# A change to a kernel

A Trainium2 kernel in Tile for eight cores. Each change is traced through the code before it is run; then its result is given, and at the end why.

## The inputs

From the reference program:

~~~python
D_MODEL = 1024
BATCH = 1
SEQ = 512
DEPTH = 2
GRID_W = 64
CTX_LEN = 256
N_MIXERS = 2
N_MLA = (DEPTH + 1) // 2
N_HYENA = DEPTH // 2
MLA_HEADS = 16
QK_NOPE = 64
QK_ROPE = 32
QK_DIM = QK_NOPE + QK_ROPE
V_HEAD = 64
Q_LORA = 512
KV_LORA = 256
ROPE_THETA = 10000.0
Q_BLOCK = 128
HY_BANDS = 16
HY_POS_DIM = 1 + 2 * HY_BANDS
HY_FILTER_HIDDEN = 64
HY_DECAY_SLOW = math.log(100.0) / 1.5
HY_DECAY_FAST = math.log(100.0) / 0.3
HY_FILTER_INIT = 0.02
D_FF = 2816
EPS = 1e-6
F32 = jnp.float32
kernel_name = 'hybrid_mla_hyena_prefix_dit'
~~~

## The kernel

This version passes the check below. Parts that the changes do not touch are left out, as marked.

~~~python
import math
import ml_dtypes
import numpy as np
import concourse.bass as bass
from concourse import mybir
BF = mybir.dt.bfloat16
HF = mybir.dt.float16
F32 = mybir.dt.float32
I32 = mybir.dt.int32
ACT = mybir.ActivationFunctionType
ALU = mybir.AluOpType
AX = mybir.AxisListType
GROUP = [list(range(8))]
RANKS = ("core_a", "core_b", "hbm")
L = 512
FF = 352
EPS = 1e-6
SCALE = 1.0 / math.sqrt(96.0)
def input_shard_spec():
    return {
        "x": (None, RANKS, None),
        "ctx": (None, RANKS, None),
# ... lines 23 to 32 left out
def _bf(a):
    return np.ascontiguousarray(np.asarray(a, dtype=np.float32).astype(ml_dtypes.bfloat16))
def _f32(a):
    return np.ascontiguousarray(np.asarray(a, dtype=np.float32))
def _rope_table(copies, scale=1.0):
    rows = L // 64
    row = np.repeat(np.arange(rows, dtype=np.float32), 64)
    col = np.tile(np.arange(64, dtype=np.float32), rows)
    half = 16
    inv = (10000.0 ** (-np.arange(0, half, 2, dtype=np.float32) / half)).astype(np.float32)
    ar, ac = row[:, None] * inv, col[:, None] * inv
    ang = np.concatenate([ar, ar, ac, ac], axis=-1)
    sign = np.where(np.arange(32) % 16 < 8, -1.0, 1.0)[:, None]
    cs = [np.cos(ang).T * scale] * copies + [np.sin(ang).T * sign * scale] * copies
    return _f32(np.concatenate(cs, axis=0))
def _pos_features():
    t = np.linspace(0.0, 1.0, L, dtype=np.float32)
    w = (2.0 * math.pi * np.arange(L, dtype=np.float32) / L).astype(np.float32)
    f = np.linspace(1e-4, 15, 16, dtype=np.float32)
    z = np.concatenate([t[:, None], np.cos(w[:, None] * f), -np.sin(w[:, None] * f)], axis=-1)
    return t, _f32(z.T)
def kernel(tc, ins, outs):
    nc = tc.nc
    pid = nc.partition_id()
    V, S, T, G, D = nc.vector, nc.scalar, nc.tensor, nc.gpsimd, nc.sync
# ... lines 58 to 70 left out
    with contextlib.ExitStack() as st:
        wp = st.enter_context(tc.sbuf_pool(name="wp", bufs=1))
        wk = st.enter_context(tc.sbuf_pool(name="wk", bufs=1))
        ps1 = tc.psum_pool(name="ps1", bufs=1)
        cur = {"p": ps1.__enter__(), "b": 3}
        ET = mybir.EngineType
        st.enter_context(tc.manual_schedule(engines={ET.PE, ET.Activation, ET.DVE, ET.Pool}))
        def sb(shape, dt, name, tag=None, bufs=None, pool=None):
            return (pool or wk).tile(list(shape), dt, name=name, tag=tag or name, bufs=bufs)
        def pt(shape, name, dt=F32, tag="b", bufs=None):
            bufs = bufs or cur["b"]
            return cur["p"].tile(list(shape), dt, name=name, tag=tag, bufs=bufs)
        def gate(load, after):
            tc.add_manual_dep(load.ins, after.ins.name,
                              mybir.DependencyInfo(mybir.DependencyClass.Sync, mybir.DependencyReason.DATA),
                              reason="load phase")
# ... lines 87 to 97 left out
        S.dma_start(out=xc[0:64, :], in_=ins["x"][0])
        S.dma_start(out=xc[64:96, :], in_=ins["ctx"][0])
        ident = sb([128, 128], BF, "ident", pool=wp)
        G.dma_start(out=ident[:], in_=id_d[:])
        rows2 = sb([118, 128], BF, "rows2", pool=wp)
        G.dma_start(out=rows2[0:96, :], in_=ins["mod_b"][:, :].rearrange("d (m p) -> (d m) p", p=128))
        G.dma_start(out=rows2[96:112, :], in_=ins["norm_mix_g"][:, :].rearrange("d (m p) -> (d m) p", p=128))
        G.dma_start(out=rows2[112:116, :], in_=ins["mla_g_q"][0].rearrange("(m p) -> m p", p=128))
        G.dma_start(out=rows2[116:118, :], in_=ins["mla_g_kv"][0].rearrange("(m p) -> m p", p=128))
        identh = sb([128, 128], HF, "identh", pool=wp)
        rows4 = sb([32, 128], BF, "rows4", pool=wp)
# ... lines 109 to 114 left out
        wuq = sb([128, 4, 192], BF, "wuq", pool=wp)
        def loads_dkv(after, k):
            gate(D.dma_start(out=wdkv[:, k:k + 4, :], in_=ins["mla_w_dkv"][0].rearrange("(k p) n -> p k n", p=128)[:, k:k + 4, :]), after)
        def loads_latent(after):
            def ld(o, i, q=D):
                gate(q.dma_start(out=o, in_=i), after)
            ld(wdq[:, 0:4, :], ins["mla_w_dq"][0].rearrange("(k p) n -> p k n", p=128)[:, 0:4, :])
            ld(wdq[:, 4:8, :], ins["mla_w_dq"][0].rearrange("(k p) n -> p k n", p=128)[:, 4:8, :])
            ld(ropek[64:128, :], rope_d[:, bass.ds(pid * 64, 64)])
            ld(wuk[:], ins["mla_w_uk"][0].rearrange("(k p) n -> p k n", p=128))
            ld(wuv[:], ins["mla_w_uv"][0].rearrange("(k p) n -> p k n", p=128))
        def loads_q(after):
            gate(D.dma_start(out=wuq[:], in_=ins["mla_w_uq"][0].rearrange("(k p) n -> p k n", p=128)), after)
            gate(D.dma_start(out=rope[:], in_=ropeq_d[:]), after)
        def loads_mwb(after):
            for hh in range(2):
                gate(D.dma_start(out=mwb[:, 2048 * hh:2048 * hh + 2048], in_=modw[0, :, 2048 + 2048 * hh:4096 + 2048 * hh]), after)
        mwb = sb([128, 4096], BF, "mwb", pool=wp)
        wo = sb([128, 8, 1024], BF, "wo", pool=wp)
        rows1 = sb([64, 128], BF, "rows1", pool=wp)
# ... lines 135 to 141 left out
        fw1b = sb([66, 64], BF, "fw1b", pool=wp)
        fcol = sb([64, 4], BF, "fcol", pool=wp)
        zf = sb([66, L], BF, "zf", pool=wp)
        fw2b = sb([64, 64], BF, "fw2b", pool=wp)
        fw3b = sb([64, 2, 128], BF, "fw3b", pool=wp)
        def load_ffn(l, after):
            src = ins["ffn_w_up"][l].rearrange("(k p) n -> p k n", p=128)
            for hh in range(2):
                for ag in range(2):
                    gate(D.dma_start(out=wup[l][:, 4 * hh:4 * hh + 4, FF * ag:FF * ag + FF],
                                     in_=src[:, 4 * hh:4 * hh + 4, bass.ds(pid * FF + 2816 * ag, FF)]), after)
            gate(D.dma_start(out=wdn[l][:, 0:2, :], in_=ins["ffn_w_down"][l, 0:256].rearrange("(k p) n -> p k n", p=128)), after)
            gate(D.dma_start(out=wdn[l][0:96, 2, :], in_=ins["ffn_w_down"][l, 256:352]), after)
        def loads_attention(after):
            def ld(o, i):
                gate(D.dma_start(out=o, in_=i), after)
# ... lines 158 to 162 left out
            for hh in range(2):
                for ag in range(2):
                    big.append((wup[0][:, 4 * hh:4 * hh + 4, FF * ag:FF * ag + FF],
                                src[:, 4 * hh:4 * hh + 4, bass.ds(pid * FF + 2816 * ag, FF)]))
            big.append((wdn[0][:, 0:2, :], ins["ffn_w_down"][0, 0:256].rearrange("(k p) n -> p k n", p=128)))
            big.append((wdn[0][0:96, 2, :], ins["ffn_w_down"][0, 256:352]))
            cw, cb = ins["ffn_conv_w"], ins["ffn_conv_b"]
            for ag in range(2):
                base = pid * FF + ag * 2816
                for l in range(2):
                    small.append((rows1[12 * ag + 6 * l:12 * ag + 6 * l + 6, :], cw[l, :, bass.ds(base, 256)].rearrange("t (j p) -> t j p", p=128)))
                small.append((rows1[24 + 6 * ag:30 + 6 * ag, 0:96], cw[:, :, bass.ds(base + 256, 96)]))
                small.append((rows1[36 + 4 * ag:40 + 4 * ag, :], cb[:, bass.ds(base, 256)].rearrange("l (j p) -> l j p", p=128)))
                small.append((rows1[44 + 2 * ag:46 + 2 * ag, 0:96], cb[:, bass.ds(base + 256, 96)]))
            small.append((rows1[48:57, :], ins["hy_conv_w"][0].rearrange("t (g c) -> t g c", g=3)[:, :, bass.ds(pid * 128, 128)]))
            small.append((rows1[57:60, :], ins["hy_b_in"][0].rearrange("(g c) -> g c", g=3)[:, bass.ds(pid * 128, 128)]))
            small.append((rows1[60:63, :], ins["hy_conv_b"][0].rearrange("(g c) -> g c", g=3)[:, bass.ds(pid * 128, 128)]))
            small.append((rows1[63:64, :], ins["hy_d_bias"][:, :]))
            for i, b in enumerate(big):
                ld(*b)
# ... lines 183 to 185 left out
        def loads_pool():
            small = []
            small.append((rows4[0:16, :], ins["norm_ffn_g"][:, :].rearrange("d (m p) -> (d m) p", p=128)))
            small.append((rows4[16:24, :], ins["final_g"][:].rearrange("(m p) -> m p", p=128)))
            small.append((rows4[24:32, :], ins["hy_b_out"][0].rearrange("(m p) -> m p", p=128)))
            for o, i in ((fcol[:, 0:1], "hy_f_b1"), (fcol[:, 1:2], "hy_f_freq1"), (fcol[:, 2:3], "hy_f_b2"), (fcol[:, 3:4], "hy_f_freq2")):
                small.append((o, ins[i][0].rearrange("(p k) -> p k", k=1)))
            small.append((decb[:], ins["hy_decay"][0:1, :].to_broadcast([128, 128])))
            small.append((tv[:], tv_d[:]))
            small.append((zf[:], zf_d[:]))
            small.append((fw1b[0:33, :], ins["hy_f_w1"][0]))
            small.append((fw1b[33:66, :], ins["hy_f_w1"][0]))
            small.append((fw2b[:], ins["hy_f_w2"][0]))
            small.append((fw3b[:], ins["hy_f_w3"][0].rearrange("h (a n) -> h a n", a=2)[:, :, bass.ds(pid * 128, 128)]))
            return small
        def loads_mod1(after):
            mw1 = sb([128, 6144], BF, "mw1", pool=wp, tag="mwb")
            for hh in range(4):
                gate(D.dma_start(out=mw1[:, 1536 * hh:1536 * hh + 1536], in_=modw[1, :, 1536 * hh:1536 * hh + 1536]), after)
            late.update(mw1=mw1)
        def loads_tlk(after):
            def ld(o, i):
                gate(D.dma_start(out=o, in_=i), after)
            tlk = [sb([128, 4, L], BF, f"tlk{i}", pool=wp, tag=("mwa", "wdkv")[i]) for i in range(2)]
            for i in range(2):
                ld(tlk[i][:], cs_lk[i].rearrange("(k p) n -> p k n", p=128))
            late.update(tlk=tlk)
        late = {}
        def loads_hyena_in(after):
            def ld(o, i):
                gate(D.dma_start(out=o, in_=i), after)
            for g in range(3):
                ld(win[:, :, g, :], ins["hy_w_in"][0].rearrange("(k p) n -> p k n", p=128)[:, :, bass.ds(pid * 128 + 1024 * g, 128)])
            tkl_t = sb([128, 2, 4, L], BF, "tkl", pool=wp, tag="wdq")
            for i in range(2):
                ld(tkl_t[:, i], cs_kl[i].rearrange("(k p) n -> p k n", p=128))
            late.update(tkl=[tkl_t[:, 0], tkl_t[:, 1]])
            for hh in range(2):
                ld(wout[:, 2 * hh:2 * hh + 2, :], ins["hy_w_out"][0].rearrange("(k p) n -> p k n", p=128)[:, 2 * hh:2 * hh + 2, :])
        def loads_hyena(after, after2):
            for hh in range(2, 4):
                gate(D.dma_start(out=wout[:, 2 * hh:2 * hh + 2, :],
                                 in_=ins["hy_w_out"][0].rearrange("(k p) n -> p k n", p=128)[:, 2 * hh:2 * hh + 2, :]), after)
            load_ffn(1, after2)
        def copy_(eng, o, i):
            return eng.copy(o, i) if eng is S else eng.tensor_copy(o, i)
        ones = sb([128, 128], BF, "ones", pool=wp)
        V.memset(ones[:], 1.0)
        onesm = sb([128, 128], BF, "onesm", pool=wp)
        V.memset(onesm[:], 1.0 / 1024.0)
        def preload(func, ap):
            if func is ACT.Ln:
                S.preload_act_table_set("natural_log_exp_and_others")
            else:
                S.activation(warm[:, 0:1], ap, func, scale=0.0, bias=1.0)
        def rsqrt(ms_ps, n_, w, name):
            x = sb([128, w], F32, name + "x", tag="rsx", bufs=2)
            S.activation(x[0:n_, :], ms_ps, ACT.Ln, bias=epst[0:n_, :])
            y = sb([128, w], F32, name + "y", tag="rsy", bufs=2)
            S.activation(y[0:n_, :], x[0:n_, :], ACT.Exp, scale=-0.5)
            return y
        def bc_tok(v, k, t):
            return v.unsqueeze(1).to_broadcast([128, k, t])
        def bc_feat(v, k, t):
            return v.unsqueeze(2).to_broadcast([128, k, t])
        def transpose_rows(rows, nrows, name, eng, **pk):
            p = pt([128, nrows], name + "p", BF, **(pk or dict(tag="m", bufs=1)))
            T.transpose(p[:], rows[:], ident[0:nrows, 0:nrows])
            o = sb([128, nrows], F32, name)
            copy_(eng, o[:], p[:])
            return o
        def heat(n_, b=False):
            if cur["b"] == 3 and not b:
                p = pt([128, 2, 512], "heat", tag="w", bufs=2)[:, 0, :]
            else:
                p = pt([128, 512], "heat")[:]
            for _ in range(n_):
                T.matmul(p.rearrange("p (a b) -> p a b", a=4), lhsT=ones[:], rhs=ones[:].unsqueeze(1).to_broadcast([128, 4, 128]),
                         start=True, stop=True)
        def open_cc(outs_, n_):
            ctx = tc.collective(replica_groups=GROUP, shared_outs=outs_, sems=n_)
            return ctx, ctx.__enter__()
        def send(cc, i, dst, src, **pat):
            inc = cc.remote_dma_broadcast_einops(dst, src, remote_sem=cc.sems[i], **pat)
            cc.wait_inc(cc.sems[i], inc, acquire=[dst])
# ... lines 271 to 296 left out
        sq = sb([128, 8, 96], BF, "sq")
        S.activation(sq[:], xtp[:], ACT.Square, scale=1.0 / 32.0)
        preload(ACT.Ln, sq[0:1, 0, 0:1])
        def modmm(w, ntile, nc_, name, parts=1):
            p = pt([128, ntile, nc_], name + "p", tag="m", bufs=1)
            n_ = ntile // parts
            def mm(i):
                for m in range(n_ * i, n_ * i + n_):
                    T.matmul(p[:, m, :], lhsT=w[:, 128 * m:128 * m + 128], rhs=sc[:, 0:nc_], start=True, stop=True)
            def done():
                o = sb([128, ntile * nc_], F32, name)
                cp = V.tensor_copy(o[:], p[:].rearrange("p m c -> p (m c)"))
                return o, cp
            if parts > 1:
                return mm, done
            mm(0)
            return done()
        def mod_sum(g, n_, name):
            o = sb([128, n_], F32, name)
            V.tensor_reduce(o[:], g[:].rearrange("p r n -> p n r"), axis=AX.X, op=ALU.add)
            return o
        ma, cp = modmm(mwa, 16, 2, "ma")
# ... lines 319 to 338 left out
        hT = sb([128, 8, 96], HF, "hT")
# ... lines 340 to 351 left out
        def rot_cols(dst, src):
            d = dst.rearrange("p k (a b c) -> p k a b c", a=2, b=2)
            s = src.rearrange("p k (a b c) -> p k a b c", a=2, b=2)
            for b in range(2):
                G.tensor_copy(d[:, :, :, b, :], s[:, :, :, 1 - b, :])
# ... lines 357 to 405 left out
        qT = [sb([128, L], HF, f"qT{h}", tag="t1", bufs=5) for h in range(2)]
# ... lines 407 to 432 left out
        t1 = sb([64, L], HF, "tq1", tag="t1", bufs=5)
# ... lines 434 to 436 left out
        for h in range(2):
            S.mul(qT[h][0:64, :], qn[64 * h:64 * h + 64, :], SCALE)
            V.tensor_tensor(qT[h][64:96, :], t1[32 * h:32 * h + 32, :], t2[32 * h:32 * h + 32, :], ALU.add)
        S.copy(va[:, :, :, 0:64], vpf[:, 0:768].rearrange("p (j h d) -> p j h d", j=6, h=2))
        nm = sb([128, 2, 4], HF, "nm")
        oq = sb([128, 4, 128], HF, "oq", tag="t1", bufs=5)
        mrow, pT, opp = {}, {}, {}
        def score(h, qt):
            sp = pt([128, 2, 512], f"sp{h}{qt}", tag="w", bufs=2)
            lq = qT[h][:, 128 * qt:128 * qt + 128]
            T.matmul(sp[:, 0, :], lhsT=lq, rhs=kT[h][:, 0:512], start=True, stop=True)
            T.matmul(sp[:, 1, 0:256], lhsT=lq, rhs=kT[h][:, 512:768], start=True, stop=True)
            V.tensor_reduce(nm[:, h, qt:qt + 1], sp[:].rearrange("p a b -> p (a b)")[:, 0:768], axis=AX.X,
                            op=ALU.max, negate=True)
        def maxrow(h, qt):
            if qt == 0:
                mrow[h] = pt([1, L], f"mrow{h}", tag="m", bufs=1)
            T.matmul(mrow[h][:, 128 * qt:128 * qt + 128], lhsT=nm[:, h, qt:qt + 1], rhs=identh[:], start=True, stop=True)
            if qt == 3:
                copy_(V if h else S, qT[h][96:97, :], mrow[h][:])
        def probs(h, j):
            if j == 0:
                pT[h] = sb([128, 6, L], HF, f"pT{h}", tag="pT", bufs=2)
            stp = pt([128, L], f"st{h}{j}")
            T.matmul(stp[:], lhsT=kT[h][:, 128 * j:128 * j + 128], rhs=qT[h][:], start=True, stop=True)
            S.activation(pT[h][:, j, :], stp[:], ACT.Exp)
        def values(h):
            op = pt([128, 4, 65], f"op{h}", tag="m", bufs=1)
            for qt in range(4):
                for j in range(6):
                    T.matmul(op[:, qt, :], lhsT=pT[h][:, j, 128 * qt:128 * qt + 128], rhs=va[:, j, h, :], start=j == 0, stop=j == 5)
            rc = sb([128, 4], F32, f"rc{h}")
            V.reciprocal(rc[:], op[:, :, 64])
            V.tensor_tensor(oq[:, :, 64 * h:64 * h + 64], op[:, :, 0:64], bc_feat(rc[:], 4, 64), ALU.mult)
        def make_A(mod, base, g, name):
            A = sb([128, 8], F32, name)
            V.scalar_tensor_tensor(A[:], mod[:, base:base + 8], 1.0, g, ALU.add, ALU.mult)
            return A
        def shift_vec(mod, base, name):
            o = sb([128, 8], HF, name)
            V.tensor_copy(o[:], mod[:, base:base + 8])
            return o
        mts = ((0, 128), (128, 256), (256, 352))
        def ffn_bias(l, Bv, **pk):
            bwp = pt([128, 2, 3], f"bw{l}", **pk)
            def mm(j):
                c0, c1_ = mts[j]
                for ag in range(2):
                    for k in range(8):
                        T.matmul(bwp[0:c1_ - c0, ag, j:j + 1], lhsT=wup[l][:, k, FF * ag + c0:FF * ag + c1_], rhs=Bv[:, k:k + 1],
                                 start=k == 0, stop=k == 7)
            def finish():
                nbw, bb = sb([128, 2, 3], F32, f"nbw{l}"), sb([128, 2, 3], F32, f"bb{l}")
                for (n, j0, j1), bias in (((128, 0, 2), biasA[:, :, l, :]), ((96, 2, 3), biasB[0:96, :, l:l + 1])):
                    V.tensor_scalar(nbw[0:n, :, j0:j1], bwp[0:n, :, j0:j1], -1.0, None, ALU.mult)
                    V.tensor_tensor(bb[0:n, :, j0:j1], bwp[0:n, :, j0:j1], s3[0:n, l, :, j0:j1], ALU.mult)
                    V.tensor_tensor(bb[0:n, :, j0:j1], bb[0:n, :, j0:j1], bias, ALU.add)
                return nbw, bb
            return mm, finish
        mb_mm, mb_done = modmm(mwb, 32, 1, "mb0", 4)
        for qt in range(4):
            score(0, qt)
            mb_mm(qt)
            heat(1, True)
        mb0, cp = mb_done()
        send(cc1, 3, mgb8[:], mb0[:], repeat="R p c -> S p R c")
        loads_mod1(cp)
        loads_tlk(cp)
        for o, i in pool_loads[9:]:
            G.dma_start(out=o, in_=i)
        score(1, 0)
        heat(1, True)
        score(1, 1)
        for qt in range(4):
            maxrow(0, qt)
        score(1, 2)
        probs(0, 0)
        probs(0, 1)
        score(1, 3)
        for j in range(2, 6):
            probs(0, j)
        for qt in range(4):
            maxrow(1, qt)
        v1 = transpose_rows(rows1, 64, "v1", V, tag="w", bufs=2)
        v4 = transpose_rows(rows4, 32, "v4", V, tag="w", bufs=2)
        dgf = sb([96, 2, 3, 96], HF, "dgf")
        dgh = sb([128, 2, 3, 128], HF, "dgh")
        dgd = sb([128, 128], HF, "dgd")
        G.tensor_scalar(dgd[:], identh[:], v1[:, 63:64], None, ALU.mult)
        for t in range(3):
            for l in range(2):
                G.tensor_scalar(dgf[:, l, t, :], identh[0:96, 0:96], v1[0:96, 30 + 3 * l + t:31 + 3 * l + t], None, ALU.mult)
            for g in range(2):
                G.tensor_scalar(dgh[:, g, t, :], identh[:], v1[:, 48 + 3 * t + g:49 + 3 * t + g], None, ALU.mult)
        probs(1, 0)
        probs(1, 1)
        probs(1, 2)
        gffn = [v4[:, 8 * l:8 + 8 * l] for l in range(2)]
        gfin = v4[:, 16:24]
        bout = v4[:, 24:32]
        mod0 = sb([128, 48], F32, "mod0")
        V.tensor_tensor(mod0[:, 16:48], mod_sum(mgb8, 32, "mgbs")[:], v2[:, 16:48], ALU.add)
        tapA = v1[:, 0:24].rearrange("p (a l t j) -> p a l t j", a=2, l=2, t=3)
        tapB = v1[:, 24:36].rearrange("p (a l t) -> p a l t", a=2, l=2)
        biasA = v1[:, 36:44].rearrange("p (a l j) -> p a l j", a=2, l=2)
        biasB = v1[:, 44:48].rearrange("p (a l) -> p a l", a=2)
        s3 = sb([128, 2, 2, 3], F32, "s3")
        V.memset(s3[:], 0.0)
        for l in range(2):
            for o, tap in ((s3[:, l, :, 0:2], lambda t: tapA[:, :, l, t, :]), (s3[0:96, l, :, 2:3], lambda t: tapB[0:96, :, l, t:t + 1])):
                V.tensor_tensor(o, tap(0), tap(1), ALU.add)
                V.tensor_tensor(o, o, tap(2), ALU.add)
        s3h = sb([128, 3], F32, "s3h")
        hyw = v1[:, 48:57].rearrange("p (t g) -> p t g", g=3)
        V.tensor_tensor(s3h[:], hyw[:, 0, :], hyw[:, 1, :], ALU.add)
        V.tensor_tensor(s3h[:], s3h[:], hyw[:, 2, :], ALU.add)
        A2 = make_A(mod0, 32, gffn[0], "A2")
        B2 = shift_vec(mod0, 24, "B2")
        values(0)
        bw_mm, bw_fin = ffn_bias(0, B2, tag="w", bufs=2)
        for j in range(3, 6):
            probs(1, j)
            bw_mm(j - 3)
        bias0 = bw_fin()
        values(1)
        dab = sb([128, 128], F32, "dab")
        S.activation(dab[:], decb[:], ACT.Abs)
        fwin = sb([128, 4, 128], F32, "fwin")
        for lt in range(4):
            S.activation(fwin[:, lt, :], dab[:], ACT.Exp, scale=tv[:, lt:lt + 1])
        otp = pt([128, L], "otp", HF)
        for qt in range(4):
            T.transpose(otp[:, 128 * qt:128 * qt + 128], oq[:, qt, :], identh[:])
        oT = sb([128, L], HF, "oT", tag="t1", bufs=5)
        V.tensor_copy(oT[:], otp[:])
        send(cc1, 4, oall[:], oT[:], rearrange="R p (S t) -> S p R t")
        fs = sb([64, 2, 2], F32, "fs")
        for i in range(2):
            V.tensor_scalar(fs[:, i, 0:1], fcol[:, 2 * i + 1:2 * i + 2], 1.0 / (2.0 * math.pi), None, ALU.mult)
            V.tensor_tensor(fs[:, i, 1:2], fs[:, i, 0:1], fcol[:, 2 * i:2 * i + 1], ALU.mult)
        fwq = sb([64, 2, 128], HF, "fwq")
        V.tensor_tensor(fwq[:, 0, :], fw3b[:, 0, :], fw3b[:, 1, :], ALU.add)
        V.tensor_tensor(fwq[:, 1, :], fw3b[:, 1, :], fw3b[:, 0, :], ALU.subtract)
        preload(ACT.Ln, fwin[0:1, 3, 0:1])
        ps1.__exit__(None, None, None)
        cur["p"] = st.enter_context(tc.psum_pool(name="ps2", bufs=1, reuse_waits="tile"))
        cur["b"] = 7
        def residual_norm(produce, xin, gate_, A, cc, s0, halls, rall, name, hooks={}):
            xo = sb([128, 8, 64], F32, name, tag="xres", bufs=2)
            sp = pt([128, 64], name + "sp", tag="m", bufs=1)
            sqs = []
            def stat(c):
                for mm in range(2):
                    T.matmul(sp[:], lhsT=onesm[:], rhs=sqs[c][:, mm, :], start=c == 0 and mm == 0, stop=c == 3 and mm == 1)
            for c in range(4):
                p = produce(c)
                if c in hooks:
                    hooks[c]()
                if c:
                    stat(c - 1)
                xa = sb([128, 2, 64], HF, f"{name}a{c}", tag="xa", bufs=4)
                for mm in range(2):
                    m = 2 * c + mm
                    V.scalar_tensor_tensor(xo[:, m, :], p[:, mm, :], gate_[:, m:m + 1], xin[:, m, :], ALU.mult, ALU.add)
                    S.mul(xa[:, mm, :], xo[:, m, :], A[:, m:m + 1])
                s2 = sb([128, 2, 64], BF, f"{name}q{c}", tag="nsq", bufs=2)
                V.tensor_tensor(s2[:], xo[:, 2 * c:2 * c + 2, :], xo[:, 2 * c:2 * c + 2, :], ALU.mult)
                sqs.append(s2)
                send(cc, s0 + c, halls[c][:], xa[:], repeat="R p m t -> S p R m t")
            if "pe" in hooks:
                hooks["pe"]()
            stat(3)
            r = rsqrt(sp[:], 128, 64, name + "r")
            send(cc, s0 + 4, rall[:], r[:, 0:64], repeat="R p t -> S p R t")
            return xo
        def out_proj(src, w, name):
            def produce(c):
                p = pt([128, 2, 64], f"{name}p{c}")
                for mm in range(2):
                    m = 2 * c + mm
                    for k in range(8):
                        T.matmul(p[:, mm, :], lhsT=w[:, k, 128 * m:128 * m + 128], rhs=src[:, k, :], start=k == 0, stop=k == 7)
                return p
            return produce
        def conv_pad(zr, n, nbw):
            G.tensor_copy(zr[0:n, 0:L + 2:L + 1], nbw.to_broadcast([n, 2]))
        def conv_zr(p, n, rall, zr):
            V.tensor_tensor(zr[0:n, 1:L + 1], p[0:n, :], rall[0:n].rearrange("p r t -> p (r t)"), ALU.mult)
        def conv_act(zr, n, w, b, name, y0_act):
            y = sb([128, L], HF, name, tag="th", bufs=4)
            if y0_act:
                S.activation(y[0:n, :], zr[0:n, 1:L + 1], ACT.Identity, bias=b, scale=w[1])
            t = sb([128, L], HF, name + "t", tag="taptmp", bufs=3)
            S.mul(t[0:n, :], zr[0:n, 0:L], w[0])
            return y, t
        def conv_taps(zr, y, t, n, w, b, y0_act, name):
            if not y0_act:
                V.tensor_scalar(y[0:n, :], zr[0:n, 1:L + 1], w[1], b, ALU.mult, ALU.add)
            t2 = sb([128, L], HF, name, tag="t2h", bufs=2)
            V.tensor_scalar(t2[0:n, :], zr[0:n, 2:L + 2], w[2], None, ALU.mult)
            V.tensor_tensor(y[0:n, :], y[0:n, :], t2[0:n, :], ALU.add)
            V.tensor_tensor(y[0:n, :], y[0:n, :], t[0:n, :], ALU.add)
        tiles = [(j, ag) for j in range(3) for ag in (1, 0)]
        def ffn_up(l, halls):
            ps = {}
            n = [mts[j][1] - mts[j][0] for j, _ in tiles]
            def up(i, k0, k1):
                j, ag = tiles[i]
                c0, c1_ = mts[j]
                if i not in ps:
                    ps[i] = pt([128, L], f"up{l}{i}")
                for k in range(k0, k1):
                    mm = T.matmul(ps[i][0:n[i], :], lhsT=wup[l][:, k, FF * ag + c0:FF * ag + c1_],
                                  rhs=halls[k // 2][:, :, k % 2, :], start=k == 0, stop=k == 7)
                return mm
            return up, ps
        def ffn(l, ups, rall, bias, hooks, next_cc):
            up, ps = ups
            act = sb([128, 3, L], HF, f"act{l}", tag="act", bufs=1)
# ... lines 656 to 661 left out
            def pad_(i):
                j, ag = tiles[i]
                zr[i] = sb([128, L + 2], HF, f"zr{l}{i}", tag="zr", bufs=4)
                conv_pad(zr[i], n[i], nbw[0:n[i], ag, j:j + 1])
            def bias_(i):
                j, ag = tiles[i]
                return bb[0:n[i], ag, j:j + 1]
            def zr_(i):
                conv_zr(ps[i], n[i], rall, zr[i])
                y[i], z[i] = conv_act(zr[i], n[i], w[i], bias_(i), f"y{l}{i}", i < 5)
            def taps(i):
                conv_taps(zr[i], y[i], z[i], n[i], w[i], bias_(i), i < 5, f"yt{l}{i}")
                z[i] = y[i]
            def silu_(i):
                s_ = sb([128, L], HF, f"sg{l}{i}", tag="sg", bufs=2)
                S.activation(s_[0:n[i], :], z[i][0:n[i], :], ACT.Silu)
                z[i] = s_
            def mult_(j):
                nn = n[2 * j]
                V.tensor_tensor(act[0:nn, j, :], z[2 * j][0:nn, :], z[2 * j + 1][0:nn, :], ALU.mult)
            def hook(i):
                if i in hooks:
                    hooks[i]()
# ... lines 685 to 698 left out
            for i in (2, 3, 4, 5):
# ... lines 700 to 703 left out
                else:
                    if i == 5:
                        hook("sin")
                        cv = pt([128, L], f"cv{l}")
                        for t in range(3):
                            T.matmul(cv[0:96, :], lhsT=dgf[:, l, t, :], rhs=zr[4][0:96, t:t + L], start=t == 0, stop=t == 2)
                    zr_(i)
                hook(("act", i))
                if i < 5:
                    taps(i - 1)
                if i == 5:
                    z[4] = sb([128, L], HF, f"sg{l}4", tag="sg", bufs=2)
                    S.activation(z[4][0:96, :], cv[0:96, :], ACT.Silu, bias=bias_(4))
                elif i % 2:
                    silu_(i - 1)
                else:
                    mult_(i // 2 - 1)
                    if i == 2:
# ... lines 722 to 729 left out
            def down(m, jj):
                if m not in dn:
                    dn[m] = pt([128, L], f"dn{l}{m}")
                for j in jj:
                    nn = mts[j][1] - mts[j][0]
                    T.matmul(dn[m][:], lhsT=wdn[l][0:nn, j, 128 * m:128 * m + 128], rhs=act[0:nn, j, :], start=j == 0, stop=j == 2)
            first = 4 if "filters" in hooks else 6
            for m in range(first):
                down(m, (0, 1))
                if m == 1:
                    hook("filters")
            for c in range(4):
                for mm in range(2):
                    m = 2 * c + mm
                    down(m, (2,) if m < first else (0, 1, 2))
                    copy_(V if mm else S, rsb[:, c, :, mm, :], dn[m][:].rearrange("p (s t) -> p s t", s=8))
                send(cc3, c, rcv[:, c], rsb[:, c], rearrange="R p S m t -> S p R m t")
                hook(("sent", c))
            preload(ACT.Ln, rsb[0:1, 3, 0, 0, 0:1])
            def produce(c):
                sm = pt([128, 2, 64], f"sm{l}{c}")
                for R in range(8):
                    T.matmul(sm[:], lhsT=identh[:], rhs=rcv[:, c, R], start=R == 0, stop=R == 7)
                return sm
            return produce, c3, cc3, extra
        MAGIC = 1.5 * 2.0 ** 23
        mod1 = sb([128, 48], F32, "mod1")
        fpq = sb([128, 2, 4, 128], BF, "fpq", tag="wq", pool=wp)
        H = sb([128, 3, 4, 128], HF, "H")
        side = {}
        def sin_a(i, lhsT, rhs, E):
            p = pt([64, L], f"f{i}p")
            T.matmul(p[:], lhsT=lhsT, rhs=rhs, start=True, stop=True)
            t = sb([64, L], F32, f"ft{i}", tag="kT0")
            S.activation(t[:], p[:], ACT.Identity, scale=fs[:, i, 0:1], bias=fs[:, i, 1:2])
            r = sb([64, L], F32, f"fr{i}", tag="kT1")
            E.tensor_scalar(r[:], t[:], MAGIC, MAGIC, ALU.add, ALU.subtract)
            E.tensor_tensor(t[:], t[:], r[:], ALU.subtract)
            side["t"] = t
        def sin_b(i):
            o = sb([64, L], HF, f"fo{i}", tag="t1", bufs=5)
            S.activation(o[:], side["t"][:], ACT.Sin, scale=2.0 * math.pi * (1.0 - 2.0 ** -22))
            side["h"] = o
        def mod1_send():
            mb1, _ = modmm(late["mw1"], 48, 1, "mb1")
            send(cc1, 10, mg18[:], mb1[:], repeat="R p c -> S p R c")
            c1.__exit__(None, None, None)
        def ffn0_start():
            preload(ACT.Silu, epst[0:1, :])
            V.tensor_tensor(mod1[:], mod_sum(mg18, 48, "mg1s")[:], v2[:, 48:96], ALU.add)
            side["A3"] = make_A(mod1, 8, gmix[1], "A3")
            side["A4"] = make_A(mod1, 32, gffn[1], "A4")
            side["B3"] = shift_vec(mod1, 0, "B3")
            side["B4"] = shift_vec(mod1, 24, "B4")
        def filters_pe():
            f0r = pt([1, 128], "f0r")
            T.matmul(f0r[:], lhsT=side["h"][:, 0:1], rhs=fw3b[:, 0, :], start=True, stop=True)
            side["f0r"] = f0r
            for a in range(2):
                f3p = pt([128, 4, 128], f"f3p{a}")
                for lt in range(4):
                    T.matmul(f3p[:, lt, :], lhsT=side["h"][:, 128 * lt:128 * lt + 128], rhs=fwq[:, a, :], start=True, stop=True)
                side[f"f3p{a}"] = f3p
        def filters_dve(a):
            V.tensor_tensor(fpq[:, a], side[f"f3p{a}"][:], fwin[:], ALU.mult)
            V.tensor_tensor(fpq[0:1, a, 0, :], side["f0r"][:], fwin[0:1, 0, :], ALU.mult)
            if a:
                V.tensor_scalar(fpq[0:1, 1, 0, :], fpq[0:1, 0, 0, :], -1.0, None, ALU.mult)
        def filter_dft(a):
            hp = pt([128, 4, 128], f"hp{a}")
            for kt in range(4):
                for lt in range(4):
                    T.matmul(hp[:, kt, :], lhsT=late["tlk"][a][:, lt, 128 * kt:128 * kt + 128], rhs=fpq[:, a, lt, :],
                             start=lt == 0, stop=lt == 3)
            side[f"hp{a}"] = hp
        def hyena_bias_pe():
            bwp = pt([128, 3], "bwh")
            side["bwh"] = bwp
            for g in range(3):
                for k in range(8):
                    T.matmul(bwp[:, g:g + 1], lhsT=win[:, k, g, :], rhs=side["B3"][:, k:k + 1], start=k == 0, stop=k == 7)
        def hyena_bias():
            bwp = side["bwh"]
            nbw, bb = sb([128, 3], F32, "nbwh"), sb([128, 3], F32, "bbh")
            V.scalar_tensor_tensor(nbw[:], bwp[:], -1.0, v1[:, 57:60], ALU.mult, ALU.subtract)
            V.tensor_tensor(bb[:], nbw[:], s3h[:], ALU.mult)
            V.tensor_tensor(bb[:], v1[:, 60:63], bb[:], ALU.subtract)
            return nbw, bb
        def norm_bufs(name):
            hs = [sb([128, 8, 2, 64], HF, f"{name}h{c}", tag=("hallA", "hallA2", "hallB", "hallB2")[c]) for c in range(4)]
            return hs, sb([128, 8, 64], F32, name + "r", tag="rall")
        def next_cc0(rcv):
            hs, ra = norm_bufs("n2")
            ctx, cc = open_cc([rcv[:]] + [x[:] for x in hs] + [ra[:]], 9)
            return ctx, cc, (hs, ra)
        sin_a(0, fw1b[:], zf[:], V)
        mod1_send()
        up0 = ffn_up(0, halls)
        x1 = residual_norm(out_proj(oall, wo, "x1"), xT[:, :, 0:64], mod0[:, 16:24], A2, cc1, 5, halls, rall, "x1",
                           {"pe": lambda: (up0[0](0, 0, 2), up0[0](1, 0, 2))})
        produce, c3, cc3, (halls, rall) = ffn(0, up0, rall, bias0, {
            "start": ffn0_start, "loads": loads_hyena_in, ("act", 0): lambda: sin_b(0),
            ("pe", 3): lambda: sin_a(1, fw2b[:], side["h"][:], G), "sin": lambda: sin_b(1), "filters": filters_pe, ("sent", 1): lambda: filters_dve(0), ("sent", 2): lambda: filters_dve(1)}, next_cc0)
        hz = {}
        def hin(g, k0, k1):
            if g not in hz:
                hz[g] = pt([128, L], f"hz{g}")
            for k in range(k0, k1):
                mm = T.matmul(hz[g][:], lhsT=win[:, k, g, :], rhs=halls[k // 2][:, :, k % 2, :], start=k == 0, stop=k == 7)
            return mm
        x2 = residual_norm(produce, x1, mod0[:, 40:48], side["A3"], cc3, 4, halls, rall, "x2",
                           {1: lambda: filter_dft(0), 3: hyena_bias_pe, "pe": lambda: (hin(2, 0, 2), hin(1, 0, 2))})
        bwh = hyena_bias()
        c3.__exit__(None, None, None)
        nbw, bb = bwh
        hw = {}
        for g in range(3):
            hw[g] = [v1[:, 48 + 3 * t + g:49 + 3 * t + g] for t in range(3)]
        hzr = [sb([128, L + 2], HF, f"hzr{g}", tag="zr", bufs=4) for g in range(3)]
        for g in (2, 1, 0):
            conv_pad(hzr[g], 128, nbw[:, g:g + 1])
        m1 = hin(2, 2, 4)
        hin(2, 4, 8)
        S.copy(H[:, 0], side["hp0"][:])
        S.copy(H[:, 2], H[:, 0])
        conv_zr(hz[2], 128, rall, hzr[2])
        z2, t2_ = conv_act(hzr[2], 128, hw[2], bb[:, 2:3], "hy2", True)
        hin(1, 2, 8)
        filter_dft(1)
        S.copy(H[:, 1], side["hp1"][:])
        t22 = sb([128, L], HF, "hyt2", tag="t2h", bufs=2)
        V.tensor_scalar(t22[:], hzr[2][:, 2:L + 2], hw[2][2], None, ALU.mult)
        V.tensor_tensor(z2[:], z2[:], t22[:], ALU.add)
        conv_zr(hz[1], 128, rall, hzr[1])
        V.tensor_tensor(z2[:], z2[:], t2_[:], ALU.add)
        def hconv(g):
            cv = pt([128, L], f"hcv{g}")
            for t in range(3):
                T.matmul(cv[:], lhsT=dgh[:, g, t, :], rhs=hzr[g][:, t:t + L], start=t == 0, stop=t == 2)
            return cv
        cv1 = hconv(1)
        vv = sb([128, L], HF, "vv", tag="t1", bufs=5)
        V.scalar_tensor_tensor(vv[:], cv1[:], bb[:, 1:2], z2[:], ALU.add, ALU.mult)
        hin(0, 0, 4)
        vtp = pt([128, L], "vtp", HF)
        for lt in range(4):
            T.transpose(vtp[:, 128 * lt:128 * lt + 128], vv[:, 128 * lt:128 * lt + 128], identh[:])
        vT = sb([128, 4, 128], HF, "vT", tag="t1", bufs=5)
        S.copy(vT[:], vtp[:].rearrange("p (a b) -> p a b", a=4))
        m2 = hin(0, 4, 8)
# ... lines 880 to 884 left out
        gb = sb([128, 8], F32, "gbout")
        G.tensor_tensor(gb[:], mod1[:, 16:24], bout, ALU.mult)
        xb = sb([128, 8, 64], F32, "xb", tag="xT")
        G.tensor_tensor(xb[:], x2[:], bc_feat(gb[:], 8, 64), ALU.add)
        yp = pt([128, L], "yp")
        Y = sb([128, 2, 4, 128], HF, "Y", tag="wkpe", pool=wp)
        for half in range(2):
# ... lines 892 to 902 left out
            P = [sb([128, 2, 2, 128], HF, f"pr{half}{i}", tag="pr", bufs=2) for i in range(2)]
            for a in range(2):
                V.tensor_tensor(P[a][:], Vs[a][:].unsqueeze(1).to_broadcast([128, 2, 2, 128]), H[:, a:a + 2, k0:k0 + 2, :], ALU.mult)
            V.tensor_tensor(Y[:, 0, k0:k0 + 2, :], P[0][:, 0], P[1][:, 0], ALU.add)
            V.tensor_tensor(Y[:, 1, k0:k0 + 2, :], P[1][:, 1], P[0][:, 1], ALU.subtract)
        cv0 = hconv(0)
        T.matmul(yp[:], lhsT=dgd[:], rhs=vv[:], start=True, stop=False)
        z0 = sb([128, L], HF, "hy0", tag="th", bufs=4)
        S.activation(z0[:], cv0[:], ACT.Identity, bias=bb[:, 0:1])
        for half in range(2):
            for a in range(2):
                for kt in range(2 * half, 2 * half + 2):
                    T.matmul(yp[:], lhsT=Y[:, a, kt, :], rhs=late["tkl"][a][:, kt, :], start=False,
                             stop=half == 1 and a == 1 and kt == 3)
        yo = sb([128, L], HF, "yo", tag="t1", bufs=5)
        V.tensor_tensor(yo[:], yp[:], z0[:], ALU.mult)
        send(cc4, 0, yall[:], yo[:], rearrange="R p (S t) -> S p R t")
        preload(ACT.Ln, Y[0:1, 0, 0, 0:1])
        bw_mm, bw_fin = ffn_bias(1, side["B4"])
        for j in range(3):
            bw_mm(j)
        bias1 = bw_fin()
        heat(3)
        up1 = ffn_up(1, halls3)
        x3 = residual_norm(out_proj(yall, wout, "x3"), xb, mod1[:, 16:24], side["A4"], cc4, 1, halls3, rall3, "x3",
                           {"pe": lambda: (up1[0](0, 0, 2), up1[0](1, 0, 2))})
        c4.__exit__(None, None, None)
        fallt = sb([64, 2, 8, 512], BF, "fallt", tag="wo", pool=wp)
        def next_cc1(rcv):
            ctx, cc = open_cc([rcv[:], fallt[:]], 6)
            return ctx, cc, None
        produce, c5, cc5, _ = ffn(1, up1, rall3, bias1, {"start": lambda: preload(ACT.Silu, epst[0:1, :])}, next_cc1)
        gate2 = mod1[:, 40:48]
        x4 = sb([128, 8, 64], F32, "x4", tag="xres", bufs=2)
        stp = pt([64, 1], "fst", tag="m", bufs=1)
        fp = [pt([64, 512], f"fp{i}", HF) for i in range(2)]
        sqs, xgs = [], []
        def fin_pe(c):
            for mm in range(2):
                m = 2 * c + mm
                T.transpose(fp[m // 4][:, 128 * (m % 4):128 * (m % 4) + 128], xgs[c][:, mm, :], identh[:])
                T.matmul(stp[:], lhsT=sqs[c][:, mm, :], rhs=onesm[:, 0:1], start=m == 0, stop=m == 7)
        for c in range(4):
# ... lines 946 to 949 left out
            for mm in range(2):
                m = 2 * c + mm
                V.scalar_tensor_tensor(x4[:, m, :], p[:, mm, :], gate2[:, m:m + 1], x3[:, m, :], ALU.mult, ALU.add)
                S.mul(xg[:, mm, :], x4[:, m, :], gfin[:, m:m + 1])
            s2 = sb([128, 2, 64], BF, f"fq{c}", tag="nsq", bufs=2)
            V.tensor_tensor(s2[:], x4[:, 2 * c:2 * c + 2, :], x4[:, 2 * c:2 * c + 2, :], ALU.mult)
# ... lines 956 to 958 left out
        rf = rsqrt(stp[:], 64, 1, "rf")
        fo = [sb([64, 512], BF, f"fo{i}", tag=("xc", "wuk")[i], pool=wp) for i in range(2)]
        ov = out[0].rearrange("(r t) (h f) -> h t r f", r=8, h=2)
        S.mul(fo[0][:], fp[0][:], rf[0:64, 0:1])
        V.tensor_scalar(fo[1][:], fp[1][:], rf[0:64, 0:1], None, ALU.mult)
        for i in range(2):
            send(cc5, 4 + i, fallt[:, i], fo[i][:], repeat="R p f -> S p R f")
        c5.__exit__(None, None, None)
        D.dma_start(out=ov[0], in_=fallt[:, 0])
        S.dma_start(out=ov[1], in_=fallt[:, 1])
~~~

## The check

Each version is built for the chip and then run in the instruction-level simulator with its race detector on. The run must end, and the outputs must be finite and agree with the reference within bounds. A version can fail by a data race, a semaphore race, a deadlock, NaN or inf, wrong values, a read of memory that it has not written, or a refusal by the build. The simulator fills memory that was never written with NaN and refuses most reads of bytes that still belong to an earlier tile. Tile gives a tile its slot at its first write; tiles of one tag take their slots in the order in which the code first writes them, while other ready work may be reordered; a deadlock over slots is found when the kernel is built.

## Change 1, to the kernel above

~~~diff
--- before.py
+++ after.py
@@ -214,16 +214,17 @@
         def loads_hyena_in(after):
             def ld(o, i):
                 gate(D.dma_start(out=o, in_=i), after)
+            loads_tlk(after)
             for g in range(3):
                 ld(win[:, :, g, :], ins["hy_w_in"][0].rearrange("(k p) n -> p k n", p=128)[:, :, bass.ds(pid * 128 + 1024 * g, 128)])
             tkl_t = sb([128, 2, 4, L], BF, "tkl", pool=wp, tag="wdq")
             for i in range(2):
                 ld(tkl_t[:, i], cs_kl[i].rearrange("(k p) n -> p k n", p=128))
             late.update(tkl=[tkl_t[:, 0], tkl_t[:, 1]])
-            for hh in range(2):
+            for hh in range(1):
                 ld(wout[:, 2 * hh:2 * hh + 2, :], ins["hy_w_out"][0].rearrange("(k p) n -> p k n", p=128)[:, 2 * hh:2 * hh + 2, :])
         def loads_hyena(after, after2):
-            for hh in range(2, 4):
+            for hh in range(1, 4):
                 gate(D.dma_start(out=wout[:, 2 * hh:2 * hh + 2, :],
                                  in_=ins["hy_w_out"][0].rearrange("(k p) n -> p k n", p=128)[:, 2 * hh:2 * hh + 2, :]), after)
             load_ffn(1, after2)
@@ -485,14 +486,35 @@
                     for k in range(8):
                         T.matmul(bwp[0:c1_ - c0, ag, j:j + 1], lhsT=wup[l][:, k, FF * ag + c0:FF * ag + c1_], rhs=Bv[:, k:k + 1],
                                  start=k == 0, stop=k == 7)
+            parts = ((128, 0, 2), (96, 2, 3))
+            nbw, bb = sb([128, 2, 3], F32, f"nbw{l}"), sb([128, 2, 3], F32, f"bb{l}")
+            def grab():
+                for n, j0, j1 in parts:
+                    V.tensor_scalar(nbw[0:n, :, j0:j1], bwp[0:n, :, j0:j1], -1.0, None, ALU.mult)
             def finish():
-                nbw, bb = sb([128, 2, 3], F32, f"nbw{l}"), sb([128, 2, 3], F32, f"bb{l}")
-                for (n, j0, j1), bias in (((128, 0, 2), biasA[:, :, l, :]), ((96, 2, 3), biasB[0:96, :, l:l + 1])):
-                    V.tensor_scalar(nbw[0:n, :, j0:j1], bwp[0:n, :, j0:j1], -1.0, None, ALU.mult)
-                    V.tensor_tensor(bb[0:n, :, j0:j1], bwp[0:n, :, j0:j1], s3[0:n, l, :, j0:j1], ALU.mult)
-                    V.tensor_tensor(bb[0:n, :, j0:j1], bb[0:n, :, j0:j1], bias, ALU.add)
+                for (n, j0, j1), bias in zip(parts, (biasA[:, :, l, :], biasB[0:96, :, l:l + 1])):
+                    V.tensor_tensor(bb[0:n, :, j0:j1], nbw[0:n, :, j0:j1], s3[0:n, l, :, j0:j1], ALU.mult)
+                    V.tensor_tensor(bb[0:n, :, j0:j1], bias, bb[0:n, :, j0:j1], ALU.subtract)
                 return nbw, bb
-            return mm, finish
+            return mm, grab, finish
+        MAGIC = 1.5 * 2.0 ** 23
+        side = {}
+        def sin_a(i, lhsT, rhs, E, early=False):
+            p = pt([64, L], f"f{i}p", **(dict(tag="w", bufs=2) if early else {}))
+            T.matmul(p[:], lhsT=lhsT, rhs=rhs, start=True, stop=True)
+            t = sb([64, L], F32, f"ft{i}", tag="hT")
+            if early:
+                V.tensor_scalar(t[:], p[:], fs[:, i, 0:1], fs[:, i, 1:2], ALU.mult, ALU.add)
+            else:
+                S.activation(t[:], p[:], ACT.Identity, scale=fs[:, i, 0:1], bias=fs[:, i, 1:2])
+            r = sb([64, L], F32, f"fr{i}", tag="sq")
+            E.tensor_scalar(r[:], t[:], MAGIC, MAGIC, ALU.add, ALU.subtract)
+            E.tensor_tensor(t[:], t[:], r[:], ALU.subtract)
+            side["t"] = t
+        def sin_b(i):
+            o = sb([64, L], HF, f"fo{i}", tag="t1", bufs=5)
+            S.activation(o[:], side["t"][:], ACT.Sin, scale=2.0 * math.pi * (1.0 - 2.0 ** -22))
+            side["h"] = o
         mb_mm, mb_done = modmm(mwb, 32, 1, "mb0", 4)
         for qt in range(4):
             score(0, qt)
@@ -501,7 +523,6 @@
         mb0, cp = mb_done()
         send(cc1, 3, mgb8[:], mb0[:], repeat="R p c -> S p R c")
         loads_mod1(cp)
-        loads_tlk(cp)
         for o, i in pool_loads[9:]:
             G.dma_start(out=o, in_=i)
         score(1, 0)
@@ -517,47 +538,25 @@
             probs(0, j)
         for qt in range(4):
             maxrow(1, qt)
-        v1 = transpose_rows(rows1, 64, "v1", V, tag="w", bufs=2)
-        v4 = transpose_rows(rows4, 32, "v4", V, tag="w", bufs=2)
-        dgf = sb([96, 2, 3, 96], HF, "dgf")
-        dgh = sb([128, 2, 3, 128], HF, "dgh")
-        dgd = sb([128, 128], HF, "dgd")
-        G.tensor_scalar(dgd[:], identh[:], v1[:, 63:64], None, ALU.mult)
-        for t in range(3):
-            for l in range(2):
-                G.tensor_scalar(dgf[:, l, t, :], identh[0:96, 0:96], v1[0:96, 30 + 3 * l + t:31 + 3 * l + t], None, ALU.mult)
-            for g in range(2):
-                G.tensor_scalar(dgh[:, g, t, :], identh[:], v1[:, 48 + 3 * t + g:49 + 3 * t + g], None, ALU.mult)
         probs(1, 0)
         probs(1, 1)
         probs(1, 2)
-        gffn = [v4[:, 8 * l:8 + 8 * l] for l in range(2)]
-        gfin = v4[:, 16:24]
-        bout = v4[:, 24:32]
         mod0 = sb([128, 48], F32, "mod0")
         V.tensor_tensor(mod0[:, 16:48], mod_sum(mgb8, 32, "mgbs")[:], v2[:, 16:48], ALU.add)
-        tapA = v1[:, 0:24].rearrange("p (a l t j) -> p a l t j", a=2, l=2, t=3)
-        tapB = v1[:, 24:36].rearrange("p (a l t) -> p a l t", a=2, l=2)
-        biasA = v1[:, 36:44].rearrange("p (a l j) -> p a l j", a=2, l=2)
-        biasB = v1[:, 44:48].rearrange("p (a l) -> p a l", a=2)
-        s3 = sb([128, 2, 2, 3], F32, "s3")
-        V.memset(s3[:], 0.0)
-        for l in range(2):
-            for o, tap in ((s3[:, l, :, 0:2], lambda t: tapA[:, :, l, t, :]), (s3[0:96, l, :, 2:3], lambda t: tapB[0:96, :, l, t:t + 1])):
-                V.tensor_tensor(o, tap(0), tap(1), ALU.add)
-                V.tensor_tensor(o, o, tap(2), ALU.add)
-        s3h = sb([128, 3], F32, "s3h")
-        hyw = v1[:, 48:57].rearrange("p (t g) -> p t g", g=3)
-        V.tensor_tensor(s3h[:], hyw[:, 0, :], hyw[:, 1, :], ALU.add)
-        V.tensor_tensor(s3h[:], s3h[:], hyw[:, 2, :], ALU.add)
-        A2 = make_A(mod0, 32, gffn[0], "A2")
         B2 = shift_vec(mod0, 24, "B2")
         values(0)
-        bw_mm, bw_fin = ffn_bias(0, B2, tag="w", bufs=2)
+        bw_mm, bw_grab0, bw_fin0 = ffn_bias(0, B2, tag="w", bufs=2)
+        fs = sb([64, 2, 2], F32, "fs")
+        for i in range(2):
+            V.tensor_scalar(fs[:, i, 0:1], fcol[:, 2 * i + 1:2 * i + 2], 1.0 / (2.0 * math.pi), None, ALU.mult)
+            V.tensor_tensor(fs[:, i, 1:2], fs[:, i, 0:1], fcol[:, 2 * i:2 * i + 1], ALU.mult)
         for j in range(3, 6):
             probs(1, j)
             bw_mm(j - 3)
-        bias0 = bw_fin()
+        bw_grab0()
+        sin_a(0, fw1b[:], zf[:], V, True)
+        v1 = transpose_rows(rows1, 64, "v1", V)
+        v4 = transpose_rows(rows4, 32, "v4", V)
         values(1)
         dab = sb([128, 128], F32, "dab")
         S.activation(dab[:], decb[:], ACT.Abs)
@@ -570,10 +569,6 @@
         oT = sb([128, L], HF, "oT", tag="t1", bufs=5)
         V.tensor_copy(oT[:], otp[:])
         send(cc1, 4, oall[:], oT[:], rearrange="R p (S t) -> S p R t")
-        fs = sb([64, 2, 2], F32, "fs")
-        for i in range(2):
-            V.tensor_scalar(fs[:, i, 0:1], fcol[:, 2 * i + 1:2 * i + 2], 1.0 / (2.0 * math.pi), None, ALU.mult)
-            V.tensor_tensor(fs[:, i, 1:2], fs[:, i, 0:1], fcol[:, 2 * i:2 * i + 1], ALU.mult)
         fwq = sb([64, 2, 128], HF, "fwq")
         V.tensor_tensor(fwq[:, 0, :], fw3b[:, 0, :], fw3b[:, 1, :], ALU.add)
         V.tensor_tensor(fwq[:, 1, :], fw3b[:, 1, :], fw3b[:, 0, :], ALU.subtract)
@@ -752,29 +747,25 @@
                     T.matmul(sm[:], lhsT=identh[:], rhs=rcv[:, c, R], start=R == 0, stop=R == 7)
                 return sm
             return produce, c3, cc3, extra
-        MAGIC = 1.5 * 2.0 ** 23
         mod1 = sb([128, 48], F32, "mod1")
         fpq = sb([128, 2, 4, 128], BF, "fpq", tag="wq", pool=wp)
         H = sb([128, 3, 4, 128], HF, "H")
-        side = {}
-        def sin_a(i, lhsT, rhs, E):
-            p = pt([64, L], f"f{i}p")
-            T.matmul(p[:], lhsT=lhsT, rhs=rhs, start=True, stop=True)
-            t = sb([64, L], F32, f"ft{i}", tag="kT0")
-            S.activation(t[:], p[:], ACT.Identity, scale=fs[:, i, 0:1], bias=fs[:, i, 1:2])
-            r = sb([64, L], F32, f"fr{i}", tag="kT1")
-            E.tensor_scalar(r[:], t[:], MAGIC, MAGIC, ALU.add, ALU.subtract)
-            E.tensor_tensor(t[:], t[:], r[:], ALU.subtract)
-            side["t"] = t
-        def sin_b(i):
-            o = sb([64, L], HF, f"fo{i}", tag="t1", bufs=5)
-            S.activation(o[:], side["t"][:], ACT.Sin, scale=2.0 * math.pi * (1.0 - 2.0 ** -22))
-            side["h"] = o
+        dgf = sb([96, 2, 3, 96], HF, "dgf")
+        dgh = sb([128, 2, 3, 128], HF, "dgh")
+        dgd = sb([128, 128], HF, "dgd")
         def mod1_send():
             mb1, _ = modmm(late["mw1"], 48, 1, "mb1")
             send(cc1, 10, mg18[:], mb1[:], repeat="R p c -> S p R c")
             c1.__exit__(None, None, None)
+        def dg_builds():
+            G.tensor_scalar(dgd[:], identh[:], v1[:, 63:64], None, ALU.mult)
+            for t in range(3):
+                for l in range(2):
+                    G.tensor_scalar(dgf[:, l, t, :], identh[0:96, 0:96], v1[0:96, 30 + 3 * l + t:31 + 3 * l + t], None, ALU.mult)
+                for g in range(2):
+                    G.tensor_scalar(dgh[:, g, t, :], identh[:], v1[:, 48 + 3 * t + g:49 + 3 * t + g], None, ALU.mult)
         def ffn0_start():
+            dg_builds()
             preload(ACT.Silu, epst[0:1, :])
             V.tensor_tensor(mod1[:], mod_sum(mg18, 48, "mg1s")[:], v2[:, 48:96], ALU.add)
             side["A3"] = make_A(mod1, 8, gmix[1], "A3")
@@ -822,11 +813,29 @@
             hs, ra = norm_bufs("n2")
             ctx, cc = open_cc([rcv[:]] + [x[:] for x in hs] + [ra[:]], 9)
             return ctx, cc, (hs, ra)
-        sin_a(0, fw1b[:], zf[:], V)
+        gffn = [v4[:, 8 * l:8 + 8 * l] for l in range(2)]
+        gfin = v4[:, 16:24]
+        bout = v4[:, 24:32]
+        A2 = make_A(mod0, 32, gffn[0], "A2")
         mod1_send()
         up0 = ffn_up(0, halls)
         x1 = residual_norm(out_proj(oall, wo, "x1"), xT[:, :, 0:64], mod0[:, 16:24], A2, cc1, 5, halls, rall, "x1",
                            {"pe": lambda: (up0[0](0, 0, 2), up0[0](1, 0, 2))})
+        tapA = v1[:, 0:24].rearrange("p (a l t j) -> p a l t j", a=2, l=2, t=3)
+        tapB = v1[:, 24:36].rearrange("p (a l t) -> p a l t", a=2, l=2)
+        biasA = v1[:, 36:44].rearrange("p (a l j) -> p a l j", a=2, l=2)
+        biasB = v1[:, 44:48].rearrange("p (a l) -> p a l", a=2)
+        s3 = sb([128, 2, 2, 3], F32, "s3")
+        V.memset(s3[:], 0.0)
+        for l in range(2):
+            for o, tap in ((s3[:, l, :, 0:2], lambda t: tapA[:, :, l, t, :]), (s3[0:96, l, :, 2:3], lambda t: tapB[0:96, :, l, t:t + 1])):
+                V.tensor_tensor(o, tap(0), tap(1), ALU.add)
+                V.tensor_tensor(o, o, tap(2), ALU.add)
+        s3h = sb([128, 3], F32, "s3h")
+        hyw = v1[:, 48:57].rearrange("p (t g) -> p t g", g=3)
+        V.tensor_tensor(s3h[:], hyw[:, 0, :], hyw[:, 1, :], ALU.add)
+        V.tensor_tensor(s3h[:], s3h[:], hyw[:, 2, :], ALU.add)
+        bias0 = bw_fin0()
         produce, c3, cc3, (halls, rall) = ffn(0, up0, rall, bias0, {
             "start": ffn0_start, "loads": loads_hyena_in, ("act", 0): lambda: sin_b(0),
             ("pe", 3): lambda: sin_a(1, fw2b[:], side["h"][:], G), "sin": lambda: sin_b(1), "filters": filters_pe, ("sent", 1): lambda: filters_dve(0), ("sent", 2): lambda: filters_dve(1)}, next_cc0)
@@ -918,9 +927,10 @@
         V.tensor_tensor(yo[:], yp[:], z0[:], ALU.mult)
         send(cc4, 0, yall[:], yo[:], rearrange="R p (S t) -> S p R t")
         preload(ACT.Ln, Y[0:1, 0, 0, 0:1])
-        bw_mm, bw_fin = ffn_bias(1, side["B4"])
+        bw_mm, bw_grab, bw_fin = ffn_bias(1, side["B4"])
         for j in range(3):
             bw_mm(j)
+        bw_grab()
         bias1 = bw_fin()
         heat(3)
         up1 = ffn_up(1, halls3)
~~~

### Trace

1. The hunks, in order.
 - `loads_hyena_in` now calls `loads_tlk(after)` first, and its wout loop has one trip. `loads_hyena` loops over `range(1, 4)`. Tiles: tags mwa, wdkv, wdq; win; wout.
 - `ffn_bias` is split into `mm, grab, finish`; nbw takes the PSUM read and bb is formed from nbw.
 - `MAGIC`, `side`, `sin_a`, `sin_b` move up. `sin_a` gets `early`, and its tiles change from tags kT0/kT1 to hT/sq.
 - The early `loads_tlk(cp)` goes.
 - The v1/v4 transposes move behind `bw_grab0()` and from PSUM tag w to tag m. `fs` moves up, and `sin_a(0)` runs in ps1, tag w.
 - dgf, dgh, dgd are declared later and built in `dg_builds`, called by `ffn0_start`.
 - gffn, gfin, bout and A2 move before `mod1_send()`; taps, s3, s3h and bias0 move after x1.
 - Layer 1 calls `bw_grab()` before `bw_fin()`.

2. Is wout fully loaded? `loads_hyena_in` has hh=0: rows 0:2. `loads_hyena` has hh=1, 2, 3: rows 2:4, 4:6, 6:8. All eight k rows are written once. The call of `loads_hyena` lies in left-out lines, but wout is first read in `out_proj(yall, wout, "x3")`, which reads through a tile that Tile tracks. The split loses no row.

3. Who sets `late["tlk"]` before its read? The only printed reader is `filter_dft`: a=0 as hook 1 of the x2 `residual_norm`, a=1 after `hin(1, 2, 8)`. Both are traced after `ffn(0, ...)` returns, and that call carries `"loads": loads_hyena_in`. The line calling that hook is left out; the same function already sets `late["tkl"]`. Slots mwa and wdkv belonged to early modulation and latent weights, whose readers precede attention, so a later first write only finds them freer. The gate is one instruction for every load of the function, and no load gates that instruction in the printed lines. No cycle appears.

4. Bias algebra. Before: bb = bw*s3 + bias. Now nbw = -bw, bb = nbw*s3, then `bias, bb, ALU.subtract` gives bias + bw*s3. Same value. The parts are (128, columns 0:2) and (96, column 2:3). For j=2, `c1_ - c0` is 96, so rows 96 to 127 of column 2 are never written by PE; `grab` reads 0:96 there and `finish` reads nbw 0:96. No unwritten byte is touched. `tensor_tensor` now has both inputs in SBUF, all starting at partition 0, so the different-quadrant hazard that the Trainium skill describes under "VectorE: DVE Perf Modes" is not met.

5. Are `s3`, `biasA`, `biasB` bound when read? `finish` alone reads them. For layer 0 it is called as `bw_fin0()` after the moved block has assigned all three; `grab` uses only parts, nbw, bwp. Layer 1 runs much later. s3 is memset before its additions, so its rows 96 to 127 are defined.

6. `sin_a(0)` inputs. `fs` reads fcol, which is items 3 to 6 of `loads_pool`; zf is item 9, the fw1b halves 10 and 11. `pool_loads[9:]` is issued before `score(1, 0)`, earlier than the new position; the issue of items 0 to 8 is not printed, but decb and tv from the same group are read by the old code, and fcol was read then too. The fs lines now stand before `bw_mm`, so the tiles carry the read-after-write edges. The matmul is K=66, out [64, 512] fp32, exactly one bank.

7. The early affine on DVE: `V.tensor_scalar(t, p, fs[.., 0:1], fs[.., 1:2], mult, add)`. One PSUM tensor input and two fp32 [64,1] scalars of equal dtype: legal. It computes p*scale + bias as Identity did. The MAGIC rounding is unchanged. Values agree.

8. Tags hT and sq: can ft0 overwrite live data? hT is [128,8,96] HF, 1536 bytes; sq the same in BF. ft and fr need 2048 bytes, so each slot grows by 512, while kT0/kT1 no longer hold a 2048-byte tile. Growth is small. hT feeds the latent projections and sq the first statistics, both before `score(0, 0)`; no printed line after that names either. Some readers sit in left-out ranges, but all those ranges precede attention. The switch away from kT0/kT1 matters: `probs(1, 3..5)` read kT[1] around the new position, and with the old tags r would have waited for kT[1]. Here it does not.

9. ft1 and fr1 reuse those slots in hook ("pe", 3). ft1 waits for `sin_b(0)`, the reader of ft0 on ACT; that hook is ("act", 0), traced earlier in ffn. fr1 waits for a DVE subtract finished long before. No circle. The order of the t1 tag (among others oq, oT, fo0, fo1, vv) is unchanged since `sin_b` stays in its hooks.

10. PSUM tags of ps1: b 3 banks, w 2 x 2 banks, m 1, in all 8. Sequence on w by hand: ..., sp12, sp13, bw0, f0p. bw0 takes sp12's slot, whose DVE reduce was traced before; f0p takes sp13's, likewise. In the old code v1p and v4p stood between; their removal removes waits only.

11. Sequence on m: mrow1, op0, v1p, v4p, op1. `values(0)` issues its PE matmuls, then DVE reciprocal and multiply read op0, all before the v1 transpose on PE. DVE next runs fs, then grab (needs PE `bw_mm(2)`), then sin_a, then the v1 copy. PE reaches the v1 transpose having issued bw_mm and the sin matmul, so DVE's waits are met by earlier PE work. v4p waits for the copy of v1, op1 for the copy of v4. Each wait points backwards in both programs. Transposes are BF from BF, even counts 64 and 32, unit step: the clean form by the Trainium skill's "PSUM — Partial Sum Buffer". They clear the bank's bits, yet nothing else accumulates in that bank then; op1's groups begin with `start=j == 0`.

12. bw0 still needs B2, and B2 needs mod0, both on DVE before `values(0)`. v1/v4 are not needed by either; `make_A(mod0, 32, gffn[0])` needs v4, and now runs after v4. Its consumer is x1's `residual_norm`, later. gmix is untouched, and `gffn[1]` is bound before ffn0_start runs.

13. dgf, dgd, dgh: declared before `ffn` is called and written by Pool from `dg_builds`. Readers: dgf at i==5 in ffn, dgh in `hconv`, dgd at yp. The position of hook "start" is left out; it already preloads Silu for the layer's `silu_` calls, before i==5. Pool reads identh and v1, both SBUF; no PSUM operand arises. tapA and tapB exist before ffn.

14. ps2 loses f0p as its first b tile, so the sequence moves by one: x1p0..3, up00, up01, up02 occupy the seven. Every later tile still needs a slot that an earlier one of the same sequence has freed. sin_a(1) keeps tag b with `early=False`. The exit of ps1 now also covers f0p, read by DVE before. No circle appears.

15. Weighing. No fault was met. The riskiest new access is ft0 and fr0 in the hT and sq slots, closed by hT and sq having no reader after attention begins; next the m chain, closed by DVE's op0 reads preceding the transposes. Left-out hook positions are the remaining doubt. The forecast is that the run ends with matching values.

Verdict before the run: it passes the check (chance of passing: 88 in 100).

### Result

The version passed the check.

## Why change 1 passed

A near version deadlocked:

~~~text
concourse.bass_interp.DeadlockException: Deadlock detected!
Core 0, ins I-779, BassTilePoolBoundary (release boundary of pool ps1) from kernel.py::572 deadlocked waiting for instruction I-985, InstTensorScalarPtr from kernel.py::492 to complete in instruction I-779
Core 0, ins I-779, BassTilePoolBoundary (release boundary of pool ps1) from kernel.py::572 deadlocked waiting for instruction I-986, InstTensorTensor from kernel.py::493 to complete in instruction I-779
Core 0, ins I-779, BassTilePoolBoundary (release boundary of pool ps1) from kernel.py::572 deadlocked waiting for instruction I-988, InstTensorScalarPtr from kernel.py::492 to complete in instruction I-779
[cut]
~~~

From that version to this one (the hunks that bear on the fault; one other is left out):

~~~diff
--- before.py
+++ after.py
@@ -487,12 +487,15 @@
                         T.matmul(bwp[0:c1_ - c0, ag, j:j + 1], lhsT=wup[l][:, k, FF * ag + c0:FF * ag + c1_], rhs=Bv[:, k:k + 1],
                                  start=k == 0, stop=k == 7)
+            parts = ((128, 0, 2), (96, 2, 3))
+            nbw, bb = sb([128, 2, 3], F32, f"nbw{l}"), sb([128, 2, 3], F32, f"bb{l}")
+            def grab():
+                for n, j0, j1 in parts:
+                    V.tensor_scalar(nbw[0:n, :, j0:j1], bwp[0:n, :, j0:j1], -1.0, None, ALU.mult)
             def finish():
-                nbw, bb = sb([128, 2, 3], F32, f"nbw{l}"), sb([128, 2, 3], F32, f"bb{l}")
-                for (n, j0, j1), bias in (((128, 0, 2), biasA[:, :, l, :]), ((96, 2, 3), biasB[0:96, :, l:l + 1])):
-                    V.tensor_scalar(nbw[0:n, :, j0:j1], bwp[0:n, :, j0:j1], -1.0, None, ALU.mult)
-                    V.tensor_tensor(bb[0:n, :, j0:j1], bwp[0:n, :, j0:j1], s3[0:n, l, :, j0:j1], ALU.mult)
-                    V.tensor_tensor(bb[0:n, :, j0:j1], bb[0:n, :, j0:j1], bias, ALU.add)
+                for (n, j0, j1), bias in zip(parts, (biasA[:, :, l, :], biasB[0:96, :, l:l + 1])):
+                    V.tensor_tensor(bb[0:n, :, j0:j1], nbw[0:n, :, j0:j1], s3[0:n, l, :, j0:j1], ALU.mult)
+                    V.tensor_tensor(bb[0:n, :, j0:j1], bias, bb[0:n, :, j0:j1], ALU.subtract)
                 return nbw, bb
-            return mm, finish
+            return mm, grab, finish
         MAGIC = 1.5 * 2.0 ** 23
         side = {}
@@ -543,5 +546,5 @@
         B2 = shift_vec(mod0, 24, "B2")
         values(0)
-        bw_mm, bw_fin0 = ffn_bias(0, B2, tag="w", bufs=2)
+        bw_mm, bw_grab0, bw_fin0 = ffn_bias(0, B2, tag="w", bufs=2)
         fs = sb([64, 2, 2], F32, "fs")
         for i in range(2):
@@ -551,4 +554,5 @@
             probs(1, j)
             bw_mm(j - 3)
+        bw_grab0()
         sin_a(0, fw1b[:], zf[:], V, True)
         v1 = transpose_rows(rows1, 64, "v1", V)
~~~

The easiest place to break was the split of `ffn_bias`. `bias0` moved behind x1, past `ps1.__exit__(None, None, None)`, because `s3`, `biasA` and `biasB` moved there. But `bwp` for layer 0 is a ps1 tile (`tag="w", bufs=2`), so its last PSUM reader must not stand in the fixed DVE order behind work that needs ps2 tiles.

`bw_grab0()`, placed before `sin_a(0, fw1b[:], zf[:], V, True)`, copies `bwp` negated into SBUF. `finish` then reads `nbw` in place of `bwp`, and no PSUM: bb = bias - nbw*s3 = bias + bw*s3.

The near version lacked the grab; its `finish` read `bwp` in `tensor_scalar` and `tensor_tensor`. The message has the boundary of pool ps1 (I-779) waiting for I-985, I-986 and I-988, two InstTensorScalarPtr and one InstTensorTensor, numbered far behind it. They are at kernel.py lines 492 and 493, which by the hunk's numbering are exactly those reads: both of the first trip of the loop in `finish` and the first of the second trip. They stand behind x1 in the fixed DVE order of `manual_schedule`, and x1 needs ps2 tiles that come after the boundary, likely the closing edge; the cut message does not print it.

The second protection is that `f0p` also lies in ps1 and its only PSUM reader, the early `V.tensor_scalar(t[:], p[:], ...)`, is issued before the exit. The rule, from the message: a pool boundary waits for every reader of the pool's tiles.

On a chip. No chip run of this version is shown, and a pass in the simulator leaves that open.

The trace in hindsight. The forecast was right, but the line that decides the case was not named as the risk. Step 4 recounts the algebra and the bytes touched, and step 5 notes that `grab` reads just parts, nbw and bwp; neither asks what would happen to `bwp` at the exit of ps1. Step 14 tests the exit for f0p only. Step 15 names the hT/sq slots and the m chain as the risks instead.

The run refuted no step of the trace. Step 10's "sp12, sp13, bw0, f0p" holds: `heat(1, True)` takes tag b and so does not enter the w sequence, and "bw0 takes sp12's slot" recounts correctly.

Steps 3, 8 and 13 rested on left-out lines; the pass settles them for the simulator only.

To carry over. When a change delays a computation past the exit of a PSUM pool, check that every read of that pool's tiles is issued before the exit and that the delayed part reads only SBUF copies.
